# A change to a kernel

A Trainium2 kernel in raw Bass. Each change is traced through the code before it is run; then its result is given, and at the end why.

## The inputs

From the reference program:

~~~python
D_MODEL = 1024
BATCH = 1
SEQ = 256
DEPTH = 2
ATTN_HEADS = 8
HEAD_DIM = 64
ATTN_WIDTH = ATTN_HEADS * HEAD_DIM
CONV_GROUPS = 8
CONV_WIDTH = D_MODEL - ATTN_WIDTH
CONV_KERNEL = 31
MIX_IN = 3 * ATTN_WIDTH + 2 * CONV_WIDTH
ROPE_THETA = 10000.0
MOBA_BLOCK = 256
MOBA_TOPK = 3
MOBA_Q_CHUNK = 32
PEER_HEADS = 8
PEER_NKEYS = 128
PEER_EXPERTS = PEER_NKEYS * PEER_NKEYS
PEER_QDIM = 256
PEER_HALF = PEER_QDIM // 2
PEER_TOPK = 16
PEER_TOK_CHUNK = 128
DEEPNORM_ALPHA = (2 * DEPTH) ** 0.25
DEEPNORM_BETA = (8 * DEPTH) ** -0.25
LN_EPS = 1e-5
kernel_name = "hymba_moba_conformer_peer_deepnorm"
_drawn_inputs = setup_inputs
def setup_inputs(seed: int = 0) -> dict:
    key = jax.random.key(seed)
    ks = jax.random.split(key, 16)
    f32 = jnp.float32
    x = jax.random.normal(ks[0], (BATCH, SEQ, D_MODEL), f32)
    col_scale = jnp.concatenate([
        jnp.ones((2 * ATTN_WIDTH,), f32),
        jnp.full((ATTN_WIDTH,), DEEPNORM_BETA, f32),
        jnp.ones((2 * CONV_WIDTH,), f32)])
    w_in = jax.random.normal(ks[1], (DEPTH, D_MODEL, MIX_IN), f32) * D_MODEL ** -0.5 * col_scale
    conv_w = jax.random.normal(ks[2], (DEPTH, CONV_KERNEL, CONV_WIDTH), f32) * CONV_KERNEL ** -0.5
    conv_b = 0.01 * jax.random.normal(ks[3], (DEPTH, CONV_WIDTH), f32)
    conv_ln_g = 1.0 + 0.01 * jax.random.normal(ks[4], (DEPTH, CONV_WIDTH), f32)
    conv_ln_b = 0.01 * jax.random.normal(ks[5], (DEPTH, CONV_WIDTH), f32)
    w_out = jax.random.normal(ks[6], (DEPTH, D_MODEL, D_MODEL), f32) * D_MODEL ** -0.5 * DEEPNORM_BETA
    ln1_g = 1.0 + 0.01 * jax.random.normal(ks[7], (DEPTH, D_MODEL), f32)
    ln1_b = 0.01 * jax.random.normal(ks[8], (DEPTH, D_MODEL), f32)
    peer_wq = jax.random.normal(ks[9], (DEPTH, D_MODEL, PEER_HEADS * PEER_QDIM), f32) * D_MODEL ** -0.5
    peer_keys = jax.random.normal(ks[10], (DEPTH, PEER_HEADS, 2, PEER_NKEYS, PEER_HALF), f32) * PEER_HALF ** -0.5
    peer_u = jax.random.normal(ks[11], (DEPTH, PEER_EXPERTS, D_MODEL), f32) * D_MODEL ** -0.5
    peer_v = jax.random.normal(ks[12], (DEPTH, PEER_EXPERTS, D_MODEL), f32) * DEEPNORM_BETA
    ln2_g = 1.0 + 0.01 * jax.random.normal(ks[13], (DEPTH, D_MODEL), f32)
    ln2_b = 0.01 * jax.random.normal(ks[14], (DEPTH, D_MODEL), f32)
    return {"x": x, "w_in": w_in, "conv_w": conv_w, "conv_b": conv_b,
            "conv_ln_g": conv_ln_g, "conv_ln_b": conv_ln_b, "w_out": w_out,
            "ln1_g": ln1_g, "ln1_b": ln1_b, "peer_wq": peer_wq, "peer_keys": peer_keys,
            "peer_u": peer_u, "peer_v": peer_v, "ln2_g": ln2_g, "ln2_b": ln2_b}
def setup_inputs(seed=0):
    import zlib
    import numpy as np
    out = dict(_drawn_inputs(seed))
    spreads = {}
    factors = {'conv_b': 2.841, 'conv_ln_g': 3.419, 'conv_ln_b': 3.476}
    for name, (base, spread) in spreads.items():
        noise = np.random.default_rng([zlib.crc32(name.encode()), seed]).standard_normal(out[name].shape)
        drawn = base * np.exp(spread * noise) if base else spread * noise
        out[name] = __import__('jax').numpy.asarray(drawn.astype(out[name].dtype))
    for name, factor in factors.items():
        out[name] = (out[name] * factor).astype(out[name].dtype)
    return out
~~~

## The kernel

This version passes the check below. Parts that the changes do not touch are left out, as marked.

~~~python
from contextlib import ExitStack
import numpy as np
import concourse.bass as bass
from concourse import mybir
P = 128
SEQ, D, DEPTH = 256, 1024, 2
HEADS, DH = 8, 64
AW = HEADS * DH
CW = D - AW
TAPS = 31
PH, NK, TOPK = 8, 128, 16
HC = 2 * PH
ALPHA = (2 * DEPTH) ** 0.25
EPS = 1e-5
SCALE = DH ** -0.5
MASKED = -1e30
LOWEST = -3e38
TT = SEQ // P
KC = D // P
CT = CW // P
PAIRS = HEADS // 2
HALF = D // 2
# ... lines 23 to 28 left out
TILES = V0 + NK
RING = 4
HI_LEAD, LO_LEAD = 3, 2
WHI_LEAD, WLO_LEAD = 2, 1
GROUP = 8
GROUPS = SEQ // GROUP
GROUP_TILES = NK // 2 // GROUPS
TURN_GROUPS = RING // GROUP_TILES
SHIFTS, SHIFTED = 4, 3
STRIP = P // SHIFTS
WINDOW = 288
TAP_STEPS = (2, 8, 8)
assert SHIFTS * TAP_STEPS[-1] == TAPS + 1
PE_SHARE = SHIFTS * TAP_STEPS[0]
REACH = [SHIFTS * (steps - 1) + SEQ for steps in TAP_STEPS]
assert max(REACH) + SHIFTS - 1 <= WINDOW
PER_CHUNK = TAPS + 3
DVE_TAPS = ((0, 0, 4, 3, 4, 4, 4, 3), (4, 6, 4, 6, 2, 0, 6, 4))
assert sum(map(sum, DVE_TAPS)) == 2 * TAPS - PE_SHARE
PROBS_RING = 4
TURNS = NK // RING
LAST = TURNS - 1
TOP_GROUPS = 4
AT_START, AT_NORM = (20, 4), (0, 44)
KEEP_X = 5
SCORE_GROUPS = HC // TOP_GROUPS
PAIR_HEADS = 2
WIDE_TURN, EXP_TURN, CHOSEN_TURN = 7, 8, 14
ADD_LAG, GELU_LAG = RING, RING - 1
G_TURN = TURNS // 2
A_RESTS = ((1, 0, 1, 0),) * 6 + ((1, 1, 1, 0),) * 2
B_RESTS = (0, 1, 1, 0)
C_RESTS = (1, 1, 1)
PARTS = 3
SEG = NK // 2
WIDE, NARROW = 4, 4
WIDE_SUMS = WIDE * TOPK
SUMS = WIDE_SUMS + (TOPK - WIDE) * NARROW
assert (WIDE + 1) * (NARROW + 1) > TOPK
DVE_STEPS = 465
class Signal:
    def __init__(self, ctx, nc, name, per_layer, unit=1, primed=0):
        self.sem = ctx.enter_context(nc.semaphore(name))
        self.per_layer, self.unit, self.primed = per_layer, unit, primed
        self.one = (self.sem, unit)
    def __call__(self, layer, k):
        return self.sem, (layer * self.per_layer + k + self.primed) * self.unit
class Steps:
    def __init__(self, engine, sem, base, per_turn):
        self.engine, self.sem, self.per_turn = engine, sem, per_turn
        self.base, self.n = base, 0
    def __call__(self, instruction):
        instruction.then_inc(self.sem, 1)
        self.n += 1
        return self.n
    def settle(self, n=None):
        self.engine.wait_ge(self.sem, self.base + (self.n if n is None else n))
    def settle_alone(self, held):
        self.settle()
        self.engine.sem_inc(held, 1)
    def turn(self, i, per_turn):
        return Steps(self.engine, self.sem, self.base + self.n + i * per_turn, per_turn)
    def ended(self, turn, turns=1):
        assert turn.n == turn.per_turn, (turn.n, turn.per_turn)
        self.n += turns * turn.n
def build(nc, x_in, stream, keys_t, conv_p, ln_p, rope, causal, x1_dram, out):
    f32, f32r, u32, bf16 = (mybir.dt.float32, mybir.dt.float32r, mybir.dt.uint32,
                            mybir.dt.bfloat16)
    ALU, ACT = mybir.AluOpType, mybir.ActivationFunctionType
    X = mybir.AxisListType.X
    ds = bass.ds
    ctx = ExitStack()
    with ctx:
        start = (nc.sbuf_base + 31) // 32 * 32
        used = [start]
        def place(name, shape, dt=f32, at=None):
            size = int(np.prod(shape[1:])) * (2 if dt == bf16 else 4)
            if at is None:
                at = used[0]
                used[0] += size
            return nc.alloc_sbuf_tensor_at(name, shape, dt, offset=at)
# ... lines 110 to 133 left out
        def inside(name, at, shape, dt=f32):
            assert at + int(np.prod(shape[1:])) * 4 <= NK * SEQ * 4
            return place(name, shape, dt, at=act + at)
# ... lines 137 to 151 left out
        k_t = inside("k_t", 63488, [P, PAIRS, SEQ])
        four_taps = inside("four_taps_of_strips", 68608, [P, SHIFTS, SHIFTED * PER_CHUNK - SHIFTS])
        tri_f = inside("causal_f", 67584, [P, P])
        pr = inside("probs", 73728, [P, PROBS_RING, 3 * P])
        p_t = inside("probs_t", 79872, [P, PROBS_RING, 3 * P])
        shifted = [inside(f"shifted_u{n}", at, [P, SHIFTS, WINDOW])
                   for n, at in enumerate((73728, 86016, 90624))]
        spread = [inside(f"spread_taps{n}", at, [P, SHIFTS, TAP_STEPS[n], STRIP])
                  for n, at in enumerate((79872, 95232, 99328))]
        mixed = inside("mixed", 104448, [P, KC, 2, SEQ], f32r)
# ... lines 162 to 179 left out
        def late(name, n, dt=f32):
            return inside(name, s_at + 1024 * n, [P, TT, PH, TOPK], dt)
# ... lines 182 to 185 left out
        gate_inv = inside("gate_inverses", s_at + 10816, [P, TT, PH])
        cut = [0]
        def piece(n):
            cut[0] += n
            assert cut[0] <= 160
            return small[:, cut[0] - n:cut[0]]
        row_max, neg_max, row_sum, row_inv = piece(16), piece(16), piece(16), piece(16)
        ln_sum, ln_mean, ln_squares = piece(2 * TT), piece(TT), piece(TT)
        ln_std, ln_rstd, eps = piece(TT), piece(TT), piece(1)
        strip_sum, strip_part = piece(STRIP), piece(STRIP)
        bank = [ctx.enter_context(nc.psum_tensor(f"bank{n}", [P, 512], f32)) for n in range(8)]
        acc_banks = bank[0:4]
        ring_banks = bank[4:8]
        ag_banks = [bank[2 * c:2 * c + 2] for c in range(CT)]
        conv_banks = {1: bank[5], 2: bank[7], 3: bank[6]}
        mean_bank, var_bank, pt_bank, pv_bank = bank[0], bank[1], bank[4], bank[5]
        score_banks = bank[6:8]
        def signal(name, per_layer, unit=1, primed=0):
            return Signal(ctx, nc, name, per_layer, unit, primed)
        raw_in = [signal(f"raw_in{j}", TILES // RING, 16) for j in range(RING)]
        hi_done = signal("hi_done", TILES)
        lo_done = [signal(f"lo_done{j}", TILES // RING) for j in range(RING)]
        tile_used = signal("tile_used", TILES, primed=RING)
        x_loaded = [signal(f"x_loaded{t}", 1, 16) for t in range(TT)]
        consts_made = signal("consts_made", 1)
        pool_setup = signal("pool_setup", 1)
        x_ready = signal("x_ready", 2 * TT, primed=2 * TT)
        xt_used = signal("first_chunks_used", 1)
        first_summed = signal("first_tokens_summed", 2)
        half_summed = signal("second_tokens_half_summed", 2)
        rope_in, ln1_in = signal("rope_in", 1, 16), signal("ln1_params_in", 2, 16)
        conv_in = signal("conv_params_in", 1, 16)
        keys_in = signal("keys_in", 1, 16)
        ln2_in = signal("ln2_params_in", 2, 16)
        xt_ps, xt_hi, xt_lo = signal("xt_ps", 8), signal("xt_hi", 8), signal("xt_lo", 8)
        sig_done, conv_u = signal("sigmoid_done", CT), signal("conv_u", CT)
        rotated, v_done = signal("rotated", 2 * TT), signal("v_done", TT)
        qk_ps, qk_done = signal("qk_t_ps", 4), signal("qk_t_done", 4)
        sc_ps = signal("scores_ps", HEADS)
        masks_made, eps_made = signal("masks_made", 2), signal("eps_made", 1)
        max_done, exp_done = signal("max_done", HEADS), signal("exp_done", 2 * HEADS)
        pr_done, pt_ps = signal("probs_done", HEADS), signal("probs_t_ps", HEADS)
        pt_done, pv_ps = signal("probs_t_done", HEADS), signal("pv_ps", PAIRS)
        mix_hi, mix_lo = signal("mixed_hi", PAIRS), signal("mixed_lo", PAIRS)
        mix_conv_hi, mix_conv = signal("mixed_conv_hi", CT), signal("mixed_conv", CT)
        acc_done, mean_ps = signal("conv_done", 1), signal("conv_mean_ps", 1)
        centred, sq_done = signal("conv_centred_done", 1), signal("conv_squares_done", 1)
        var_ps, var_done = signal("conv_var_ps", 1), signal("conv_var_done", 1)
        std_done, normed = signal("conv_std_done", 1), signal("conv_normed", CT)
        silu_done = signal("silu_done", CT)
        ln_meaned, ln_squared = signal("ln_mean", 2 * TT), signal("ln_squares", 2 * TT)
        ln_root = signal("ln_root", 2 * TT)
        x1_ready = signal("x1_ready", 2 * TT)
        x1_kept, x1_back = signal("x1_in_dram", TT, 16), signal("x1_back", TT, 16)
        u_kept = signal("u_in_dram", SHIFTED, 16)
        shifted_in = signal("shifted_u_in", SHIFTED * SHIFTS, 16)
        four_taps_in = signal("four_taps_in", SHIFTS, 16)
        strips_summed = signal("strip_sums", SHIFTS - 1)
        spread_made, conv_ps = signal("spread_taps_made", SHIFTED), signal("conv_ps", SHIFTED)
        conv_out = signal("conv_ps_out", 2)
        qp_done, sp_ps = signal("peer_q_done", HC), signal("peer_scores_ps", TT * 4)
        s_done = signal("peer_scores_done", TT * 4)
        best_done, gate_exp = signal("best_done", 1), signal("gate_exp", 1)
        chosen, chosen_ps = signal("chosen", 1), signal("chosen_t_ps", TT)
        tables = signal("chosen_tables", TT)
        n_wide = NK - RING * WIDE_TURN
        u_half, u_added = signal("u_half_kept", n_wide), signal("u_added", n_wide)
        gelu_done = signal("gelu_done", NK, primed=RING)
        hot_done, gated_done = signal("onehots_done", 2 * GROUPS), signal("gated_done", 2 * GROUPS)
        blocks_made = signal("key_blocks_made", 5)
        g_ps, w_done = signal("gate_matrix_ps", 2 * GROUPS), signal("w_done", 2 * GROUPS, primed=2)
        whi_done, wlo_done = signal("w_hi_done", NK), signal("w_lo_done", NK)
        out_done = signal("out_done", 1, 16)
        act_held = ctx.enter_context(nc.semaphore("act_held"))
        pe_held = ctx.enter_context(nc.semaphore("pe_held"))
        dve_held = ctx.enter_context(nc.semaphore("dve_held"))
        pool_held = ctx.enter_context(nc.semaphore("pool_held"))
        dve_steps = ctx.enter_context(nc.semaphore("dve_steps"))
        block = ctx.enter_context(nc.Block())
        @block.sync
        def _(sp):
            def load(turn, rows, j):
                sp.wait_ge(*lo_done[j](0, turn))
                sp.dma_start(raw[:, j, :], stream[ds((RING * rows + j) * P, P), :])\
                  .then_inc(*raw_in[j].one)
            sp.dma_start(raw[:, 0, :], stream[0:P, :]).then_inc(*raw_in[0].one)
            for t in range(TT):
                sp.dma_start(x[:, t, :], x_in[t * P:(t + 1) * P, :]).then_inc(*x_loaded[t].one)
            for j in range(1, RING):
                sp.dma_start(raw[:, j, :], stream[j * P:(j + 1) * P, :]).then_inc(*raw_in[j].one)
            turns = TILES // RING
            attn, conv = WO0 // RING, WO0 // RING + 1
            for layer in range(DEPTH):
                first = layer * turns
                if layer:
                    sp.wait_ge(*tile_used(layer - 1, TILES))
                sp.dma_start(conv_sb[:, :, :], conv_p[ds(layer * P, P), :]).then_inc(*conv_in.one)
                for s in range(SHIFTS):
                    column = (CT - SHIFTED) * PER_CHUNK + s
                    sp.dma_start(four_taps[s * STRIP:(s + 1) * STRIP, :, :],
                                 conv_p[ds(layer * P, P),
                                        column:column + SHIFTED * PER_CHUNK - SHIFTS]
                                 .rearrange("(b c) n -> c b n", c=STRIP))\
                      .then_inc(*four_taps_in.one)
                sp.dma_start(rope_sb[:, :, :, :], rope).then_inc(*rope_in.one)
                with sp.Fori(first + 1, first + attn) as turn:
                    for j in range(RING):
                        load(turn, turn, j)
                for turn, rows in ((attn, conv), (conv, attn)):
                    for j in range(RING):
# ... lines 296 to 319 left out
            def diagonal(s):
                return ident[:, s * STRIP:(s + 1) * STRIP]
# ... lines 322 to 330 left out
            for layer in range(DEPTH):
                def w_rest(i, j):
                    pool.wait_ge(*whi_done(layer, RING * i + (j + 1)))
                    nc.gpsimd.tensor_tensor(
                        ws[:, j, 1, :], h[:, ds(i * (RING * SEQ) + j * SEQ, SEQ)],
                        ws[:, j, 0, :].bitcast(f32), ALU.subtract).then_inc(*wlo_done.one)
                with pool.Fori(0, TURNS) as i:
                    for j in range(RING):
                        w_rest(i, j)
        @block.scalar
        def _(act):
            act.wait_ge(*consts_made(0, 1))
            for _ in range(RING):
                act.sem_inc(gelu_done.sem, 1)
            for layer in range(DEPTH):
                def head(turn, j):
                    turn, j = turn + j // RING, j % RING
                    act.wait_ge(*raw_in[j](layer, turn + 1))
                    act.wait_ge(*tile_used(layer, RING * turn + (j - RING + 1)))
                    nc.scalar.activation(hi[:, j, :], raw[:, j, :], ACT.Copy).then_inc(*hi_done.one)
                def x_heads(done):
                    for c in range(4):
                        act.wait_ge(*xt_ps(layer, done + c + 1))
                        nc.scalar.activation(
                            xt[:, 2 * c:2 * c + 2, 0, :],
                            ring_banks[c][:, :].rearrange("p (k t) -> p k t", k=2), ACT.Copy)\
                          .then_inc(*xt_hi.one)
                def root(which, t):
                    act.wait_ge(*ln_meaned(layer, TT * which + t + 1))
                    nc.scalar.activation(ln_spare[:, :], res[:, t, :], ACT.Square,
                                         bias=ln_mean[:, t:t + 1],
                                         accum_out=ln_squares[:, t:t + 1])\
                      .then_inc(*ln_squared.one)
                    act.wait_ge(*ln_squared(layer, TT * which + t + 1))
                    nc.scalar.activation(ln_std[:, t:t + 1], ln_squares[:, t:t + 1], ACT.Sqrt,
                                         scale=1.0 / D, bias=eps[:, :]).then_inc(*ln_root.one)
                if layer == 0:
                    act.wait_ge(*eps_made(0, 1))
                if layer == 0:
                    head(0, AG0)
                x_heads(0)
                for n in range(AG0 + (2 if layer else 1), AG0 + HI_LEAD):
                    head(0, n)
                def qk_transposed(c):
                    act.wait_ge(*qk_ps(layer, c + 1))
                    nc.scalar.activation((q_t, k_t)[c // 2][:, 2 * (c % 2):2 * (c % 2) + 2, :],
                                         acc_banks[c][:, :]
                                         .rearrange("p (k t) -> p k t", k=2),
                                         ACT.Copy).then_inc(*qk_done.one)
                def kept_columns(n, s=0, width=WINDOW):
                    return x1_dram[0:P, n * WINDOW + s:n * WINDOW + s + width]
                def keep_u(n):
                    act.wait_ge(*conv_u(layer, CT - SHIFTED + n + 1))
                    act.dma_start(kept_columns(n), u_pad[:, CT - SHIFTED + n, :])\
                       .then_inc(*u_kept.one)
                def load_shifted(n):
                    act.wait_ge(*u_kept(layer, n + 1))
                    for s in range(SHIFTS):
                        act.dma_start(shifted[n][s * STRIP:(s + 1) * STRIP, :, 0:REACH[n]],
                                      kept_columns(n, s, REACH[n])
                                      .rearrange("(b c) t -> c b t", c=STRIP))\
                           .then_inc(*shifted_in.one)
                for n in range(AG0, QKV0):
                    head(0, n + HI_LEAD)
                    c = (n - AG0) // 2
                    if (n - AG0) % 2:
                        act.wait_ge(*tile_used(layer, n + 1))
                        nc.scalar.activation(sg[:, c, :], ag_banks[c][1][:, 0:SEQ],
                                             ACT.Sigmoid).then_inc(*sig_done.one)
                    if n == AG0 + 4:
                        keep_u(0)
                    if n == AG0 + 5:
                        load_shifted(0)
                    if n == AG0 + 6:
                        keep_u(1)
                load_shifted(1)
                def conv_from_ps(c):
                    act.wait_ge(*conv_ps(layer, c))
                    nc.scalar.activation(acc[:, c, :], conv_banks[c][:, 0:SEQ], ACT.Identity,
                                         scale=1.0, bias=conv_sb[:, c, TAPS:TAPS + 1])\
                      .then_inc(*conv_out.one)
                for m in range(KC):
                    head(0, QKV0 + m + HI_LEAD)
                    if m == 0:
                        keep_u(2)
                    if m == 1:
                        load_shifted(2)
                    if m == 4:
                        conv_from_ps(2)
                    if m == 6:
                        conv_from_ps(3)
                    if m == KC - 1:
                        qk_transposed(0)
                        qk_transposed(1)
                head(0, WO0 - 1)
                act.dma_start(ln1_g[:, :], ln_p[ds(layer * 4, 1), :].to_broadcast([P, D]))\
                   .then_inc(*ln1_in.one)
                act.dma_start(ln1_b[:, :], ln_p[ds(layer * 4 + 1, 1), :].to_broadcast([P, D]))\
                   .then_inc(*ln1_in.one)
                def probs_transposed(g):
                    act.wait_ge(*pt_ps(layer, g + 1))
                    nc.scalar.activation(p_t[:, g % PROBS_RING, :], pt_bank[:, 0:3 * P], ACT.Copy)\
                      .then_inc(*pt_done.one)
                def pv_heads(pair):
                    act.wait_ge(*pv_ps(layer, pair + 1))
                    nc.scalar.activation(mixed[:, pair, 0, :], pv_bank[:, 0:SEQ], ACT.Copy)\
                      .then_inc(*mix_hi.one)
                def exps(g):
                    act.wait_ge(*max_done(layer, g + 1))
                    slot = g % PROBS_RING
                    for t, (c0, c1) in enumerate(((0, P), (P, 3 * P))):
                        nc.scalar.activation(pr[:, slot, c0:c1], score_banks[g % 2][:, c0:c1],
                                             ACT.Exp, scale=SCALE,
                                             bias=neg_max[:, 2 * g + t:2 * g + t + 1],
                                             accum_out=row_sum[:, 2 * g + t:2 * g + t + 1])\
                          .then_inc(*exp_done.one)
                act.wait_ge(*centred(layer, 1))
                nc.scalar.activation(sq[:, :, :], xc[:, :, :], ACT.Square)\
                  .then_inc(*sq_done.one)
                nc.scalar.preload_act_table(ACT.Sqrt)
                head(0, WO0)
                act.wait_ge(*var_done(layer, 1))
                nc.scalar.activation(rstd[:, 0, :], rstd[:, 1, :], ACT.Sqrt)\
                  .then_inc(*std_done.one)
                nc.scalar.preload_act_table(ACT.Silu)
                for c in range(CT):
                    act.wait_ge(*normed(layer, c + 1))
                    nc.scalar.activation(sq[:, c, :], xc[:, c, :], ACT.Silu,
                                         bias=conv_sb[:, c, TAPS + 2:TAPS + 3],
                                         scale=conv_sb[:, c, TAPS + 1:TAPS + 2])\
                      .then_inc(*silu_done.one)
                    act.wait_ge(*silu_done(layer, c + 1))
                    nc.scalar.activation(mixed[:, PAIRS + c, 0, :], sq[:, c, :], ACT.Copy)\
                      .then_inc(*mix_conv_hi.one)
                    if c == 0:
                        qk_transposed(2)
                        qk_transposed(3)
                nc.scalar.preload_act_table(ACT.Exp)
                exps(0)
                act.wait_ge(*tile_used(layer, WO0))
# ... lines 471 to 494 left out
                def score_group(c):
                    for t in range(TT):
                        act.wait_ge(*sp_ps(layer, TT * c + t + 1))
                        at = (t * HC + c * TOP_GROUPS) * NK
                        nc.scalar.activation(s_sb[:, at:at + TOP_GROUPS * NK],
                                             ring_banks[(TT * c + t) % 4][:, :], ACT.Copy)\
                          .then_inc(*s_done.one)
# ... lines 502 to 514 left out
                def u_block(i, j):
                    return h[:, ds(i * (RING * SEQ) + j * SEQ, SEQ)]
                def late_gelu(i, j):
                    act.wait_ge(*u_added(layer, RING * (i - WIDE_TURN) + (j + 1)))
                    act.sem_inc(act_held, 1)
                    nc.scalar.activation(u_block(i, j), u_block(i, j), ACT.Gelu)\
                      .then_inc(*gelu_done.one)
# ... lines 522 to 537 left out
                def last_gelus(i):
                    for j in range(RING - GELU_LAG, RING):
                        late_gelu(i, j)
# ... lines 541 to 557 left out
                def w_head(i, j):
                    i, j = i + j // RING, j % RING
                    act.wait_ge(*tile_used(layer, RING * i + (V0 + j - RING + 1)))
                    nc.scalar.activation(ws[:, j, 0, :], h[:, ds(i * (RING * SEQ) + j * SEQ, SEQ)],
                                         ACT.Copy).then_inc(*whi_done.one)
                def first_w_heads():
                    act.wait_ge(*w_done(layer, GROUPS))
                    act.wait_ge(*xt_used(layer, 1))
                    for b in range(WHI_LEAD):
                        nc.scalar.activation(ws[:, b, 0, :], h[:, b * SEQ:(b + 1) * SEQ],
                                             ACT.Copy).then_inc(*whi_done.one)
                u_turn(LAST, before_last=first_w_heads)
                last_gelus(LAST)
                def v_turn(i):
                    for j in range(RING):
                        head(i + V0 // RING, j + HI_LEAD)
                        w_head(i, j + WHI_LEAD)
# ... lines 575 to 603 left out
        def _(dve):
# ... lines 605 to 619 left out
            for layer in range(DEPTH):
                step = Steps(dve, dve_steps, layer * DVE_STEPS, DVE_STEPS)
                def rest(turn, j):
                    turn, j = turn + j // RING, j % RING
                    dve.wait_ge(*hi_done(layer, RING * turn + (j + 1)))
                    vec.tensor_tensor(lo[:, j, :], raw[:, j, :], hi[:, j, :].bitcast(f32),
                                      ALU.subtract).then_inc(*lo_done[j].one)
                def add_halves(i, j):
                    dve.wait_ge(*u_half(layer, RING * (i - WIDE_TURN) + (j + 1)))
                    here = h[:, ds(i * (RING * SEQ) + j * SEQ, SEQ)]
                    vec.tensor_tensor(here, ring_banks[j][:, 0:SEQ], here, ALU.add)\
                       .then_inc(*u_added.one)
                def x_rests(done):
                    for c in range(4):
                        dve.wait_ge(*xt_hi(layer, done + c + 1))
                        vec.tensor_tensor(xt[:, 2 * c:2 * c + 2, 1, :],
                                          ring_banks[c][:, :].rearrange("p (k t) -> p k t", k=2),
                                          xt[:, 2 * c:2 * c + 2, 0, :].bitcast(f32),
                                          ALU.subtract).then_inc(*xt_lo.one)
                def layer_norm(which, gain, shift, last):
                    halves = [slice(c * HALF, (c + 1) * HALF) for c in range(2)]
                    def summed(t, c):
                        cols = halves[c]
                        step(vec.scalar_tensor_tensor(
                            res[:, t, cols], x[:, t, cols], ALPHA, acc_banks[2 * t + c][:, :],
                            ALU.mult, ALU.add,
                            accum_out=ln_sum[:, 2 * t + c:2 * t + c + 1]))
                    def centred_gain(t):
                        step.settle()
                        vec.tensor_scalar(ln_mean[:, t:t + 1], ln_sum[:, 2 * t:2 * t + 1],
                                          ln_sum[:, 2 * t + 1:2 * t + 2], -1.0 / D,
                                          ALU.add, ALU.mult).then_inc(*ln_meaned.one)
                        dve.wait_ge(*ln_meaned(layer, TT * which + t + 1))
                        for cols in halves:
                            step(vec.scalar_tensor_tensor(
                                x[:, t, cols], res[:, t, cols], ln_mean[:, t:t + 1],
                                gain[:, cols], ALU.add, ALU.mult))
                    def scaled_shift(t):
                        dve.wait_ge(*ln_root(layer, TT * which + t + 1))
                        step(vec.reciprocal(ln_rstd[:, t:t + 1], ln_std[:, t:t + 1]))
                        step.settle()
                        for cols in halves:
                            vec.scalar_tensor_tensor(
                                x[:, t, cols], x[:, t, cols], ln_rstd[:, t:t + 1],
                                shift[:, cols], ALU.mult, ALU.add).then_inc(*last.one)
# ... lines 665 to 716 left out
                def spread_taps():
                    dve.wait_ge(*four_taps_in(layer, SHIFTS))
                    dve.wait_ge(*strips_summed(0, SHIFTS - 1))
                    past = slice(PER_CHUNK + TAPS - SHIFTS + 1, SHIFTED * PER_CHUNK - SHIFTS,
                                 PER_CHUNK)
                    step(vec.memset(four_taps[(SHIFTS - 1) * STRIP:, :, past], 0.0))
                    step.settle()
                    for n, count in enumerate(TAP_STEPS):
                        first = n * PER_CHUNK
                        taps_of = slice(first, first + SHIFTS * (count - 1) + 1, SHIFTS)
                        shape = [P, SHIFTS, count, STRIP]
                        vec.tensor_tensor(
                            spread[n][:, :, :, :],
# ... lines 730 to 762 left out
                def row_maxima(g):
                    dve.wait_ge(*sc_ps(layer, g + 1))
                    for t, (c0, c1) in enumerate(((0, P), (P, 3 * P))):
                        step(vec.reduce_max(row_max[:, 2 * g + t:2 * g + t + 1],
                                            score_banks[g % 2][:, c0:c1], X))
                    step.settle()
                    vec.tensor_scalar(neg_max[:, 2 * g:2 * g + 2], row_max[:, 2 * g:2 * g + 2],
                                      -SCALE, None, ALU.mult).then_inc(*max_done.one)
                def normalise(g):
                    dve.wait_ge(*exp_done(layer, 2 * g + 2))
                    step(vec.reciprocal(row_inv[:, 2 * g:2 * g + 2], row_sum[:, 2 * g:2 * g + 2]))
                    step.settle()
                    here = pr[:, g % PROBS_RING]
                    step(vec.tensor_scalar(here[:, 0:P], here[:, 0:P],
                                           row_inv[:, 2 * g:2 * g + 1], None, ALU.mult))
                    vec.tensor_scalar(here[:, P:3 * P], here[:, P:3 * P],
                                      row_inv[:, 2 * g + 1:2 * g + 2], None, ALU.mult)\
                       .then_inc(*pr_done.one)
                def pv_rests(pair):
                    dve.wait_ge(*mix_hi(layer, pair + 1))
                    vec.tensor_tensor(mixed[:, pair, 1, :], pv_bank[:, 0:SEQ],
                                      mixed[:, pair, 0, :].bitcast(f32), ALU.subtract)\
                       .then_inc(*mix_lo.one)
                def conv_rest(c):
                    dve.wait_ge(*mix_conv_hi(layer, c + 1))
                    vec.tensor_tensor(mixed[:, PAIRS + c, 1, :], sq[:, c, :],
                                      mixed[:, PAIRS + c, 0, :].bitcast(f32), ALU.subtract)\
                       .then_inc(*mix_conv.one)
# ... lines 791 to 834 left out
                def more_rests(count):
                    for n in range(made[0], made[0] + count):
                        rest(0, n)
                        if n - ADD_LAG >= U0 + RING * WIDE_TURN:
                            add_halves((n - ADD_LAG - U0) // RING, n % RING)
                    made[0] += count
# ... lines 841 to 894 left out
                def whole(t):
                    return t[:, :, :, :]
# ... lines 897 to 993 left out
                def u_rest(i, j, alone=False):
                    rest(i + U0 // RING, j + LO_LEAD)
                    if not alone:
                        add_halves(i + (j + LO_LEAD) // RING - ADD_LAG // RING,
                                   (j + LO_LEAD) % RING)
                def u_rests(i):
                    for j in range(RING):
                        u_rest(i, j)
# ... lines 1002 to 1004 left out
                def one_hots(seg, i, k):
                    tok = ds(i * (TURN_GROUPS * GROUP) + k * GROUP, GROUP)
                    shape = [P, GROUP, 3, SEG // 2, 2]
                    vec.tensor_tensor(
                        one_hot[:, :, :].rearrange("p t (n k e) -> p t n k e", n=3, e=2),
                        key_block[:, 2 * seg:2 * seg + 3].rearrange("p n (k e) -> p n k e", e=2)
                        [:, None, :, :, :].to_broadcast(shape),
                        i_t[:, tok][:, :, :, None, :].to_broadcast(shape),
                        ALU.is_equal).then_inc(*hot_done.one)
                def gated(seg, i, k):
                    dve.wait_ge(*hot_done(layer, seg * GROUPS + TURN_GROUPS * i + (k + 1)))
                    vec.tensor_tensor(
                        gated_a[:, :, :, :].rearrange("p n t (k e) -> p n t k e", e=2),
                        one_hot[:, :, 0:SEG].rearrange("p t (k e) -> p t k e", e=2)
                        [:, None, :, :, :].to_broadcast(pairs),
                        gate_part[:, ds(i * TURN_GROUPS + k, 1)]
                        .rearrange("p g n t e -> p (g n) t e")
                        [:, :, :, None, :].to_broadcast(pairs),
                        ALU.mult).then_inc(*gated_done.one)
                def gate_block(seg, i, k):
                    dve.wait_ge(*g_ps(layer, seg * GROUPS + TURN_GROUPS * i + (k + 1)))
                    here = h_blocks[:, seg * SEG:(seg + 1) * SEG,
                                    ds(i * (TURN_GROUPS * GROUP) + k * GROUP, GROUP)]
                    src = (acc_banks, ring_banks)[seg][k % 2][:, :]
                    vec.tensor_tensor(here, src.rearrange("p (t b) -> p b t", b=SEG), here,
                                      ALU.mult).then_inc(*w_done.one)
# ... lines 1031 to 1070 left out
        def _(pe):
# ... lines 1072 to 1076 left out
            for layer in range(DEPTH):
                def keep_clock(count, t):
                    for n in range(count):
                        c, k = n % 4, n // 4 % 2
                        mm(ring_banks[c][:, k * SEQ + t * P:k * SEQ + (t + 1) * P],
                           ident_b[:, :], tri[:, :], start=True, stop=True)
                def transpose_x(ready, before, clock_products):
                    for t in range(TT):
                        keep_clock(clock_products[t], t)
                        for c in range(4):
                            if c % 2 == 0:
                                pe.wait_ge(*ready(layer, 2 * t + c // 2 + 1 - before))
                            for k in range(2):
                                last = nc.tensor.transpose(
                                    ring_banks[c][:, k * SEQ + t * P:k * SEQ + (t + 1) * P],
                                    x[:, t, (2 * c + k) * P:(2 * c + k + 1) * P], ident[:, :])
                            if t == TT - 1:
                                last.then_inc(*xt_ps.one)
                def weight(part, slot, k):
                    return (hi, lo)[part][:, slot, k * P:(k + 1) * P]
                def tile_by_x(slot, dst):
                    for k in range(KC):
                        mm(dst, weight(0, slot, k), xt[:, k, 0, :], start=k == 0, stop=False)
                        mm(dst, weight(0, slot, k), xt[:, k, 1, :], start=False, stop=False)
                        last = mm(dst, weight(1, slot, k), xt[:, k, 0, :], start=False,
                                  stop=k == KC - 1)
                    last.then_inc(*tile_used.one)
# ... lines 1104 to 1122 left out
                def tokens_by_tile(t, slot, stationary, chunks, banks, first, final):
                    for n, (k, col, c) in enumerate(chunks):
                        dst, cols = banks[c][:, :], slice(col, col + HALF)
                        begin = first and n < len(banks)
                        end = final and n >= len(chunks) - len(banks)
                        mm(dst, stationary(0, t, k), hi[:, slot, cols], start=begin, stop=False)
                        mm(dst, stationary(0, t, k), lo[:, slot, cols], start=False, stop=False)
                        last = mm(dst, stationary(1, t, k), hi[:, slot, cols], start=False,
                                  stop=end)
                    return last
                def by_tile(slot, stationary, chunks, banks, first, final):
                    for t in range(TT):
                        last = tokens_by_tile(t, slot, stationary, chunks, banks[t], first, final)
                    last.then_inc(*tile_used.one)
                def last_tiles(wait, stationary):
                    halves = [(0, 0, 0), (0, HALF, 1)]
                    def piece_of(t, j, chunks):
                        return tokens_by_tile(
                            t, j, lambda part, t, k: stationary(part, t, j), chunks,
                            model_banks[t], False, j == RING - 1)
                    for j in range(RING):
                        wait(j)
                        last = piece_of(0, j, halves)
                    last.then_inc(*first_summed.one)
                    for c in range(2):
                        for j in range(RING):
                            last = piece_of(1, j, halves[c:c + 1])
                            if c == 1:
                                last.then_inc(*tile_used.one)
                            elif j == RING - 1:
                                last.then_inc(*half_summed.one)
                def x_part(part, t, k):
                    return xt[:, k, part, t * P:(t + 1) * P]
                def mixed_part(part, t, k):
                    return mixed[:, k, part, t * P:(t + 1) * P]
                model_banks = [[acc_banks[2 * t], acc_banks[2 * t + 1]] for t in range(TT)]
                transpose_x(x_ready, 2 * TT, AT_NORM if layer else AT_START)
                def qk_transposed(c):
                    src = (q_sb, k_sb)[c // 2]
                    pe.wait_ge(*rotated(layer, 2 if c < 2 else 4))
                    for k in range(2):
                        pair = 2 * (c % 2) + k
                        for t in range(TT):
                            last = nc.tensor.transpose(
                                acc_banks[c][:, k * SEQ + t * P:k * SEQ + (t + 1) * P],
                                src[:, t, pair * P:(pair + 1) * P], ident[:, :])
                    last.then_inc(*qk_ps.one)
                early = 2 if layer else 1
                first_by_x(AG0, [ag_banks[0][e][:, 0:SEQ] for e in range(early)], 0)
                for n in range(AG0 + early, QKV0):
                    pe.wait_ge(*lo_done[n % RING](layer, n // RING + 1))
                    tile_by_x(n % RING, ag_banks[(n - AG0) // 2][(n - AG0) % 2][:, 0:SEQ])
                def conv_chunk(n):
                    pe.wait_ge(*spread_made(layer, n + 1))
                    pe.wait_ge(*shifted_in(layer, SHIFTS * (n + 1)))
                    dst = conv_banks[CT - SHIFTED + n]
                    for k in range(TAP_STEPS[n]):
                        for b in range(SHIFTS):
                            last = mm(dst[b * STRIP:(b + 1) * STRIP, 0:SEQ], spread[n][:, b, k, :],
                                      shifted[n][:, b, SHIFTS * k:SHIFTS * k + SEQ],
                                      start=k == 0, stop=k == TAP_STEPS[n] - 1)
                    last.then_inc(*conv_ps.one)
                def qkv_tile(n):
                    g, m = (n - QKV0) // 4, (n - QKV0) % 4
                    pe.wait_ge(*lo_done[n % RING](layer, n // RING + 1))
                    by_tile(n % RING, x_part, [(2 * m, 0, 0), (2 * m + 1, HALF, 0)],
                            [[bank[2 * g]], [bank[2 * g + 1]]], m == 0, m == 3)
                for m in range(KC):
                    if m % 4 == 0:
                        pe.wait_ge(*conv_u(layer, m // 4 + 1))
                    qkv_tile(QKV0 + m)
                    if m == 0:
                        pe.wait_ge(*conv_u(layer, CT))
                    if m in (0, 2, 4):
                        conv_chunk(m // 2)
                    if m == KC - 2:
                        qk_transposed(0)
                        qk_transposed(1)
                def scores(g):
                    if g >= 2:
                        pe.wait_ge(*exp_done(layer, 2 * (g - 1)))
                    dst = score_banks[g % 2]
                    rows = slice(DH * (g % 2), DH * (g % 2) + DH)
                    mm(dst[:, 0:P], ident_b[:, :], tri[:, :], start=True, stop=False)
                    mm(dst[:, 0:P], q_t[rows, g // 2, 0:P], k_t[rows, g // 2, 0:P],
                       start=False, stop=True)
                    mm(dst[:, P:3 * P], q_t[rows, g // 2, P:2 * P], k_t[rows, g // 2, :],
                       start=True, stop=False)
                    mm(dst[:, 2 * P:3 * P], ident_b[:, :], tri[:, :], start=False, stop=True)\
                      .then_inc(*sc_ps.one)
                def probs_transposed(g):
                    pe.wait_ge(*pr_done(layer, g + 1))
                    if g >= 1:
                        pe.wait_ge(*pt_done(layer, g))
                    for c in range(3):
                        last = nc.tensor.transpose(pt_bank[:, c * P:(c + 1) * P],
                                                   pr[:, g % PROBS_RING, c * P:(c + 1) * P],
                                                   ident[:, :])
                    last.then_inc(*pt_ps.one)
                def weighted_values(pair):
                    if pair:
                        pe.wait_ge(*mix_lo(layer, pair))
                    for e in range(2):
                        g = 2 * pair + e
                        pe.wait_ge(*pt_done(layer, g + 1))
                        rows, cols = slice(DH * e, DH * e + DH), slice(g * DH, (g + 1) * DH)
                        mm(pv_bank[rows, 0:SEQ], v_sb[:, 0, cols],
                           p_t[:, g % PROBS_RING, 0:2 * P], start=True, stop=False)
                        last = mm(pv_bank[rows, P:SEQ], v_sb[:, 1, cols],
                                  p_t[:, g % PROBS_RING, 2 * P:3 * P], start=False, stop=True)
                    last.then_inc(*pv_ps.one)
                def conv_project(c, t):
                    n = WO0 + c
                    pe.wait_ge(*mix_conv(layer, c + 1))
                    pe.wait_ge(*lo_done[n % RING](layer, n // RING + 1))
                    last = tokens_by_tile(t, n % RING, mixed_part,
                                          [(PAIRS + c, 0, 0), (PAIRS + c, HALF, 1)],
                                          model_banks[t], c == 0, False)
                    if t == TT - 1:
                        last.then_inc(*tile_used.one)
                pe.wait_ge(*qk_done(layer, 2))
                pe.wait_ge(*conv_out(layer, 2))
                pe.wait_ge(*acc_done(layer, 1))
                for c in range(CT):
                    last = mm(mean_bank[:, 0:SEQ], ones[:, :], acc[:, c, :], start=c == 0,
                              stop=c == CT - 1)
                last.then_inc(*mean_ps.one)
                qkv_tile(WO0 - 4)
# ... lines 1251 to 1273 left out
                def attention_ready(c):
                    n = WO0 + CT + c
                    if c == 1:
                        weighted_values(PAIRS - 1)
                    pe.wait_ge(*mix_lo(layer, c + 1))
                    pe.wait_ge(*lo_done[n % RING](layer, n // RING + 1))
                last_tiles(attention_ready, lambda part, t, c: mixed_part(part, t, c))
                def key_scores(c):
                    pe.wait_ge(*qp_done(layer, TOP_GROUPS * (c + 1)))
                    pe.wait_ge(*keys_in(layer, 1))
                    for t in range(TT):
                        if c >= 2:
                            pe.wait_ge(*s_done(layer, TT * (c - 2) + t + 1))
                        for k in range(TOP_GROUPS):
                            g = TOP_GROUPS * c + k
                            last = mm(ring_banks[(TT * c + t) % 4][:, k * NK:(k + 1) * NK],
                                      qp_t[:, g, t * P:(t + 1) * P], keys_sb[:, g, :],
                                      start=True, stop=True)
                        last.then_inc(*sp_ps.one)
# ... lines 1293 to 1301 left out
                def u_ready(i, j):
                    pe.wait_ge(*lo_done[j](layer, i + (U0 // RING + 1)))
                def u_tile(i, j):
                    u_ready(i, j)
                    pe.wait_ge(*gelu_done(layer, RING * i + (j - RING + 1)))
                    tile_by_x(j, ring_banks[j][:, 0:SEQ])
# ... lines 1308 to 1322 left out
                def later_u_tile(i, j, last_of_x=False):
                    wide_u_tile(i, j, u_added(layer, RING * (i - WIDE_TURN) + (j - RING + 1)),
                                last_of_x)
                def gate_matrices(seg, i, k):
                    pe.wait_ge(*gated_done(layer, seg * GROUPS + TURN_GROUPS * i + (k + 1)))
                    pe.wait_ge(*w_done(layer, seg * GROUPS + TURN_GROUPS * i + (k - 1)))
                    for t in range(GROUP):
                        dst = (acc_banks, ring_banks)[seg][k % 2][:, t * SEG:(t + 1) * SEG]
                        for part in range(PARTS):
                            last = mm(dst, one_hot[:, t, SEG:], gated_a[:, part, t, :],
                                      start=part == 0, stop=part == PARTS - 1)
                    last.then_inc(*g_ps.one)
# ... lines 1335 to 1367 left out
                def v_part(j):
                    return lambda part, t, k: ws[:, j, part, t * P:(t + 1) * P]
                def v_turn(i, first=False, gates=False):
                    for j in range(RING):
                        if gates and j % GROUP_TILES == 0:
                            gate_matrices(1, i, j // GROUP_TILES)
                        v_ready(i, j)
                        by_tile(j, v_part(j), [(0, 0, 0), (0, HALF, 1)], model_banks,
                                first and j == 0, False)
                def v_ready(i, j):
                    pe.wait_ge(*lo_done[j](layer, i + (V0 // RING + 1)))
                    pe.wait_ge(*wlo_done(layer, RING * i + (j + 1)))
# ... lines 1380 to 1386 left out
def rope_table():
    inv = np.power(np.float32(10000.0), -np.arange(0, DH, 2, dtype=np.float32) / DH)
    ang = np.arange(SEQ, dtype=np.float32)[:, None] * inv[None, :].astype(np.float32)
    cos, sin = np.cos(ang), np.sin(ang)
    both = np.stack([np.concatenate([cos, cos], 1), np.concatenate([-sin, sin], 1)], 1)
    return both.reshape(TT, P, 2, DH).transpose(1, 0, 2, 3).astype(np.float32)
def causal_table():
    tri = np.where(np.arange(P)[None, :] <= np.arange(P)[:, None], 0.0, MASKED)
    return np.concatenate([tri, np.zeros((P, P)), tri], 1).astype(np.float32)
def kernel(x, w_in, conv_w, conv_b, conv_ln_g, conv_ln_b, w_out, ln1_g, ln1_b,
# ... lines 1397 to 1400 left out
    L = DEPTH
# ... lines 1402 to 1419 left out
    args = [nc.dram_tensor(f"in_{name}", a.shape, mybir.dt.float32, kind="ExternalInput").ap()
            for name, a in arrays.items()]
    result = nc.dram_tensor("result", (SEQ, D), mybir.dt.float32, kind="ExternalOutput").ap()
    x1_dram = nc.dram_tensor("x1_kept", (SEQ, D), mybir.dt.float32, kind="Internal").ap()
# ... lines 1424 to 1427 left out
~~~

## The check

Each version is built for the chip and then run in the instruction-level simulator with its race detector on. The run must end, and the outputs must be finite and agree with the reference within bounds. A version can fail by a data race, a semaphore race, a deadlock, NaN or inf, wrong values, a read of memory that it has not written, or a refusal by the build. The simulator fills memory that was never written with NaN and refuses most reads of bytes that still belong to an earlier tile. The race detector takes semaphore waits and drains, with what follows from them, as order. Queue order serves between TensorE's matmuls and transposes, except in the row-tile case below; on another engine it does not order a compute instruction's write after an earlier compute instruction's read, whatever the distance. It also counts as data races, when nothing orders them, two engines on one PSUM bank and 32-partition quadrant, reads included; two matmuls from different row tiles of one tiling mode into one bank and quadrant; and two Pool instructions in which different Q7 cores both read or both write the same 16 partitions, the cores being counted from each operand's start partition. A wait on an engine's compute instruction covers its earlier compute instructions. Most reads of SBUF or PSUM bytes last written under another tensor's name are refused, padding included.

## Change 1, to the kernel above

~~~diff
--- before.py
+++ after.py
@@ -403,7 +403,6 @@
                         load_shifted(0)
                     if n == AG0 + 6:
                         keep_u(1)
-                load_shifted(1)
                 def conv_from_ps(c):
                     act.wait_ge(*conv_ps(layer, c))
                     nc.scalar.activation(acc[:, c, :], conv_banks[c][:, 0:SEQ], ACT.Identity,
@@ -413,7 +412,8 @@
                     head(0, QKV0 + m + HI_LEAD)
                     if m == 0:
                         keep_u(2)
-                    if m == 1:
+                        load_shifted(1)
+                    if m == 2:
                         load_shifted(2)
                     if m == 4:
                         conv_from_ps(2)
@@ -1191,9 +1191,9 @@
                     if m % 4 == 0:
                         pe.wait_ge(*conv_u(layer, m // 4 + 1))
                     qkv_tile(QKV0 + m)
-                    if m == 0:
+                    if m == 1:
                         pe.wait_ge(*conv_u(layer, CT))
-                    if m in (0, 2, 4):
+                    if m in (1, 3, 5):
                         conv_chunk(m // 2)
                     if m == KC - 2:
                         qk_transposed(0)
~~~

### Trace

1. Hunk by hunk.
   - ACT loses `load_shifted(1)` before the `m` loop.
   - ACT now issues `load_shifted(1)` at m=0, after `keep_u(2)`, and moves `load_shifted(2)` from m=1 to m=2. Touched: `x1_dram`, `shifted[1]`, `shifted[2]`, `u_kept`, `shifted_in`.
   - PE moves the `conv_u(layer, CT)` wait to m=1 and the chunks to m=1,3,5. Touched: banks 5, 7, 6, `spread`, `shifted`, `conv_ps`.

2. Chunk indices. `m // 2` for 1, 3, 5 gives 0, 1, 2, as 0, 2, 4 did. `conv_banks[CT - SHIFTED + n]` is `conv_banks[1+n]`: banks 5, 7, 6. The three `conv_ps` increments keep their order.

3. Is a bank still being read as an ag bank? `ag_banks` c=2 holds banks 4,5 and c=3 holds 6,7. The m=1 wait for `conv_u` 4 comes before chunk 0, so their consumers are through. Meanwhile `qkv_tile` at m=0 and m=1 writes only banks 0 and 1, and m=0 still waits for `conv_u` 1. At m=4 to 7 it writes banks 2 and 3 after `conv_u` 2. No chunk shares a bank with an open qkv group.

4. Can ACT stall PE? ACT m=0: `head(QKV0+3)` needs tile QKV0-1 used, then `keep_u(2)` needs `conv_u` 4. PE m=0 can run without chunk 0. ACT m=4: `head(QKV0+7)` needs tile QKV0+3 used, then `conv_from_ps(2)` waits for `conv_ps` 2. PE raises that after qkv tile m=3, whose head came at ACT m=0; the chunk needs `load_shifted(1)`, also from ACT m=0. ACT m=6 has issued `head(QKV0+9)` and waits for `conv_ps` 3, raised at PE m=5, with its head from m=2 and `load_shifted(2)` from m=2. No cycle forms between these two.

5. Can DVE close a cycle? Its wait for `conv_ps` 1 and its `m` loop are left out. Chunk 0 now also needs `lo_done` for QKV0+1. `DVE_TAPS` puts 22 taps in the first phase and 32 in the second, 54 in all, which is `2 * TAPS - PE_SHARE` for two chunks together, so DVE's taps end only at m=7 of the second phase. With `LO_LEAD` 2, the rest of QKV0+1 should precede that point. The exact line is unseen.

6. Does the wait on `u_kept` still identify its DMA? Before, `load_shifted(1)` waited for 2·16=32 in layer 0 before `keep_u(2)` was issued. Now `keep_u(2)` may be in flight, so up to 48 increments can arrive. The Trainium skill's DMA page warns that with two DMAs in flight on one semaphore a threshold can pass before the earlier has fully landed. On silicon, 32 could include parts of `keep_u(2)`, and `kept_columns(1)` could be read early. This is a genuine hardware exposure.

7. Would the check report it? The kernel that passes offers a comparison in the same shape: `load_shifted(0)` issues four DMAs on `shifted_in`, and `load_shifted(1)` four more from ACT with no wait for the first four. PE waits for 4·16=64 after `qkv_tile(QKV0)`, with up to 128 possible; nothing printed orders ACT's second batch after PE's wait. That passes, so increments from one issuing queue seem to be accepted there as ordered. `keep_u(1)` and `keep_u(2)` likewise share the ACT queue. This is inference from a result, not an order the skill grants.

8. Later `u_kept` use: `load_shifted(2)` waits for 48, all three writes. `kept_columns(0..2)` are columns 0-287, 288-575, 576-863, disjoint, and the highest is below 1024. The next layer's thresholds start at 64, after the full 48 was waited for.

9. Do later overlays meet the delayed reads? `shifted[0]` spans 73728-78336 under `pr`; `spread[0]` spans 79872-80896 under `p_t`. Both are read by chunk 0 at PE m=1, before any `scores`, so `exps` and `probs_transposed` in ACT follow through `sc_ps` and `pt_ps`. `shifted[1]` 86016-90624 and `shifted[2]` 90624-95232 are disjoint and lie past `p_t`.

10. Bank reuse. Scores go to banks 6 and 7 after `conv_out` 2; bank 5 is rewritten by `qkv_tile(WO0 - 4)` after `acc_done`. Chunk 2 at m=5 precedes `qk_transposed(0)` and `qk_transposed(1)` at m=6, which write banks 0 and 1.

11. Weighing. Deadlock and bank conflict close on printed lines apart from the unseen DVE wait. The riskiest access is the DRAM read by `load_shifted(1)` behind `act.wait_ge(*u_kept(layer, n + 1))` with `keep_u(2)` outstanding; a semaphore race would come first if reported. The equal pattern on `shifted_in` makes a pass the likelier forecast.

Verdict before the run: it passes the check (chance of passing: 64 in 100).

### Result

The version failed with a semaphore race.

~~~text
SemaphoreRace: Activation (I-566) waits for semaphore $160 u_in_dram >= 32, which can be met by Activation (I-554) (incremented it to 32) and also by Activation (I-564) (incremented it to 48): on hardware the wait may pass after either.
~~~

## Trying a fix

Step 6 found it: I-566 is the `u_in_dram` wait in `load_shifted(1)`, I-554 likely `keep_u(1)`, and I-564 likely `keep_u(2)`. This repair issues the third write after that wait. Swapping the two calls also puts `load_shifted(1)` before the write that `load_shifted(2)` awaits, protecting `shifted_in`.

~~~diff
--- before.py
+++ after.py
@@ -412,6 +412,6 @@
                     head(0, QKV0 + m + HI_LEAD)
                     if m == 0:
+                        load_shifted(1)
                         keep_u(2)
-                        load_shifted(1)
                     if m == 2:
                         load_shifted(2)
~~~

The wait for 32 now precedes the DMA that could raise `u_in_dram` to 48, and the order of ACT's DMAs is that of the passing kernel, so `shifted_in` keeps its order too. No count or space changes. The remaining risk is the later chunks on PE: a left-out DVE wait for `conv_ps`, or a left-out write over `shifted` or `spread` ordered only by an earlier tile. Steps 4 and 9 make a pass the likelier result. Chance of passing: 75 in 100.

The patched version passed the check.

The run confirms that moving `keep_u(2)` behind the wait for 32 clears the check, and that no left-out DVE wait or write which the forecast feared was reported; the patched version was not run on a chip. The patch cures the fault. All three chunks stay one turn later on PE, and `load_shifted(1)` and `load_shifted(2)` stay later on ACT; given up is the overlap of the third store with the end of the second. No other printed line needs mending.

## Why change 1 failed

An increment that a wait for at least a count did not count is safe if it is ordered after the wait, or after the increments that the wait counted. Before the change, `load_shifted(1)` stood before the `m` loop, so its wait ended before `keep_u(2)` was issued.

By the Trainium skill's DMA page, a DMA's engines finish independently: in layer 0, fifteen increments of `keep_u(1)` and one of `keep_u(2)` could pass the wait while a share of `kept_columns(1)` has not landed.

The trace in hindsight. Step 6 found the fault with the right numbers. Step 7 dismissed it: "increments from one issuing queue seem to be accepted there as ordered". One queue gives no such order across its engines. Step 7's "up to 128 possible" is also too low: in the passing kernel ACT's m=1 head needs only tile QKV0 used, which PE raises before its wait, so `load_shifted(2)` can be in flight too and the count can reach 192.

The two semaphores are not alike, so the "equal pattern" on which step 11 rests its forecast does not exist. In the passing kernel `keep_u(1)` is issued after `load_shifted(0)`, and `load_shifted(1)` waits for its full count. All these DMAs have an outermost dimension of 32 or 128 partitions, so each uses 16 engines, and by the Trainium skill's DMA page an engine's increment lands after its earlier writes. The second batch on `shifted_in` therefore follows the first batch's increments, though not PE's wait. Nothing of the kind stood between `keep_u(1)` and `keep_u(2)` after the change.

The printed order was the better comparison: `load_shifted(0)` waits for 16 before `keep_u(1)`, and `load_shifted(1)` for 32 before `keep_u(2)`. The change removed the second of these protections. It also let `load_shifted(2)` wait for a store issued before `load_shifted(1)`, which left the second and third batches on `shifted_in` unordered. The patched version restores both.

To carry over. When a move puts a DMA ahead of a wait on the semaphore that it increments, check whether that wait still asks for everything in flight. An intermediate threshold identifies no transfer, even when all are issued from one queue, unless the later one's increments are ordered after the wait, or after all the increments that the wait counts; issuing the later one only after the earlier one's full count has arrived gives that order.
